# A change to a kernel

A Trainium2 kernel in Tile for eight cores. Each change is traced through the code before it is run; then its result is given, and at the end why.

## The inputs

From the reference program:

~~~python
D_MODEL = 1024
BATCH = 1
SEQ = 1024
DEPTH = 2
GRID_W = 64
CTX_LEN = 256
HEAD_DIM = 64
NA_HEADS = 6
NA_DIM = NA_HEADS * HEAD_DIM
NA_ROWS = 8
NA_COLS = 16
NA_QBLOCK = 16
NA_KSPAN = 32
HG_HEADS = 6
HG_DK = 64
HG_DV = 64
HG_DIM = HG_HEADS * HG_DV
HG_CHUNK = 64
CONV_DIM = 256
CONV_WIDTH = 3
MIX_DIM = NA_DIM + HG_DIM + CONV_DIM
N_EXPERTS = 16
EXPERT_DIM = 512
EC_CAPACITY_FACTOR = 2
ROPE_BASE = 10000.0
NORM_EPS = 1e-6
N_MOD = 6
kernel_name = 'hybrid_na_hgrn2_shortconv_ecmoe_dit'
_drawn_inputs = setup_float32
def setup_float32(seed: int = 0) -> dict:
    key = jax.random.key(0)
    ks = jax.random.split(key, 20)
    nrm = jax.random.normal
    d = D_MODEL
    in_cols = sum(_in_sizes())
    return {
        'x': nrm(ks[0], (BATCH, SEQ, d), jnp.float32),
        'c': nrm(ks[1], (BATCH, d), jnp.float32),
        'ctx': nrm(ks[2], (BATCH, CTX_LEN, d), jnp.float32),
        'c_ctx': nrm(ks[3], (d,), jnp.float32),
        'w_mod': nrm(ks[4], (DEPTH, d, N_MOD * d), jnp.float32) * (0.5 * d ** -0.5),
        'b_mod': 0.02 * nrm(ks[5], (DEPTH, N_MOD * d), jnp.float32),
        'norm1_w': 1.0 + 0.1 * nrm(ks[6], (DEPTH, d), jnp.float32),
        'w_in': nrm(ks[7], (DEPTH, d, in_cols), jnp.float32) * d ** -0.5,
        'na_q_norm': 1.0 + 0.1 * nrm(ks[8], (DEPTH, HEAD_DIM), jnp.float32),
        'na_k_norm': 1.0 + 0.1 * nrm(ks[9], (DEPTH, HEAD_DIM), jnp.float32),
        'na_rpb': 0.5 * nrm(ks[10], (DEPTH, NA_HEADS, 2 * NA_ROWS - 1, 2 * NA_COLS - 1), jnp.float32),
        'hg_lb_logits': nrm(ks[11], (2, DEPTH, HG_HEADS * HG_DK), jnp.float32),
        'hg_norm': 1.0 + 0.1 * nrm(ks[12], (DEPTH, HG_DV), jnp.float32),
        'conv_w': nrm(ks[13], (DEPTH, CONV_WIDTH, CONV_DIM), jnp.float32) * CONV_WIDTH ** -0.5,
        'w_out': nrm(ks[14], (DEPTH, MIX_DIM, d), jnp.float32) * MIX_DIM ** -0.5,
        'norm2_w': 1.0 + 0.1 * nrm(ks[15], (DEPTH, d), jnp.float32),
        'w_router': nrm(ks[16], (DEPTH, d, N_EXPERTS), jnp.float32) * d ** -0.5,
        'w_exp_gate': nrm(ks[17], (DEPTH, N_EXPERTS, d, EXPERT_DIM), jnp.float32) * d ** -0.5,
        'w_exp_up': nrm(ks[18], (DEPTH, N_EXPERTS, d, EXPERT_DIM), jnp.float32) * d ** -0.5,
        'w_exp_down': nrm(ks[19], (DEPTH, N_EXPERTS, EXPERT_DIM, d), jnp.float32) * EXPERT_DIM ** -0.5,
    }
def setup_float32(seed=0):
    import zlib
    import numpy as np
    out = dict(_drawn_inputs(seed))
    spreads = {}
    factors = {'ctx': 2.939, 'na_q_norm': 8.0, 'na_k_norm': 8.0, 'na_rpb': 6.267, 'hg_norm': 3.305}
    for name, (base, spread) in spreads.items():
        noise = np.random.default_rng([zlib.crc32(name.encode()), seed]).standard_normal(out[name].shape)
        drawn = base * np.exp(spread * noise) if base else spread * noise
        out[name] = jnp.asarray(drawn.astype(out[name].dtype))
    for name, factor in factors.items():
        out[name] = (out[name] * factor).astype(out[name].dtype)
    return out
def setup_inputs():
    return {k: jnp.asarray(v).astype(jnp.bfloat16) for k, v in setup_float32(0).items()}
~~~

## The kernel

This version passes the check below. Parts that the changes do not touch are left out, as marked.

~~~python
import numpy as np
import ml_dtypes
import concourse.bass as bass
from concourse import mybir
BF = mybir.dt.bfloat16
F32 = mybir.dt.float32
AF = mybir.ActivationFunctionType
ALU = mybir.AluOpType
AX = mybir.AxisListType
G8 = [list(range(8))]
T, C, TC = 128, 32, 160
RB = 4
NEG = -1e30
FMIN = float(np.exp(-9.0))
def _tap(nc, name, ap):
    pass
def input_shard_spec():
    a = ("core_a", "core_b", "hbm")
    return {
        "x": (None, a, None),
        "ctx": (None, a, None),
        "w_mod": (None, None, a),
        "b_mod": (None, a),
        "w_exp_gate": (None, a, None, None),
        "w_exp_up": (None, a, None, None),
        "w_exp_down": (None, a, None, None),
    }
def _tables():
    t = {}
    eye = np.eye(128, dtype=np.float32)
    rot = np.zeros((128, 128), np.float32)
# ... lines 32 to 35 left out
        rot[src, m] = -1.0 if blk % 2 == 0 else 1.0
    bones = np.kron(np.eye(2), np.ones((64, 64))).astype(np.float32) / 64.0
# ... lines 38 to 43 left out
    iota = np.tile(np.arange(128, dtype=np.float32), (128, 1))
    thr = np.where(s[None, :] < s[:, None], -1e-37, 0.0).astype(np.float32)
    flip = np.kron(np.eye(2), np.eye(64)[::-1]).astype(np.float32)
    t["cbf"] = np.concatenate([eye, bones, gm.reshape(128, -1), iota, thr, flip], axis=1).astype(ml_dtypes.bfloat16)
    rst = np.ones((128, 960), np.float32)
    rst[:, ::32] = 0
    cnt = np.tile(128.0 * (7 - np.arange(8, dtype=np.float32)), (128, 1))
# ... lines 51 to 53 left out
    pc = np.zeros((8, 128, 320 + 192), np.float32)
    nam = np.full((8, 128, 10, 64), NEG, np.float32)
# ... lines 56 to 72 left out
        kb = min(max(c - 2, 0), 3)
# ... lines 74 to 83 left out
def kernel(tc, ins, outs):
    nc = tc.nc
    V, S, Gp, PE = nc.vector, nc.scalar, nc.gpsimd, nc.tensor
    tabs = {k: nc.inline_tensor(v, name="tab_" + k) for k, v in _tables().items()}
    pid = nc.partition_id()
    kb = (0xFE40 >> (pid * 2)) % 4
    def exch(items):
        with tc.collective(replica_groups=G8, shared_outs=[it[0] for it in items], sems=len(items)) as cc:
            incs = []
            for sem, (o, i, kind, pat) in zip(cc.sems, items):
                incs.append(cc.remote_dma_broadcast_einops(o, i, remote_sem=sem, **{kind: pat}))
            for sem, inc, it in zip(cc.sems, incs, items):
                cc.wait_inc(sem, inc, acquire=[it[0]])
    from contextlib import ExitStack
    es = ExitStack()
    with es:
        cp = es.enter_context(tc.sbuf_pool(name="cp", bufs=1))
        wp = es.enter_context(tc.sbuf_pool(name="wp", bufs=1))
        xp = es.enter_context(tc.sbuf_pool(name="xp", bufs=1))
        ps = es.enter_context(tc.psum_pool(name="ps", bufs=1))
        def b1(shape=(128, 512), dt=F32):
            return ps.tile(list(shape), dt, name="b1", tag="b1", bufs=4)
        def b2(shape=(128, 1024), dt=F32):
            return ps.tile(list(shape), dt, name="b2", tag="b2", bufs=2)
        cvec = cp.tile([128, 2, 8], BF, name="cvec")
        nc.sync.dma_start(out=cvec[:, 0], in_=ins["c"][0].rearrange("(p k) -> p k", k=8))
        nc.sync.dma_start(out=cvec[:, 1], in_=ins["c_ctx"][:].rearrange("(p k) -> p k", k=8))
        def ring(src, gate=None):
            w = wp.tile([128, 8, 384], BF, name="win", tag="win", bufs=RB)
            n = src.shape[2]
            if gate is not None:
                Gp.tensor_copy(w[0:1, 0, 0:1], gate)
            nc.sync.dma_start(out=w[:, :, 0:n], in_=src)
            return w
        def load_wm(l):
            v_ = ins["w_mod"][l].rearrange("(p k) n -> p k n", k=8)
            return [ring(v_[:, :, 384 * hf:384 * hf + 384]) for hf in range(2)]
        WORD = [1, 0, 2, 4, 5, 6, 3, 8, 9, 7]
        def load_win(l, gate=None, g0=0):
            v_ = ins["w_in"][l].rearrange("(p k) n -> p k n", k=8)
            return {ci: ring(v_[:, :, ci * 384:(ci + 1) * 384], gate if g0 <= i < RB else None) for i, ci in enumerate(WORD)}
        def load_wo(l):
            v_ = ins["w_out"][l].rearrange("(b p) n -> p b n", p=128)
            return [(ring(v_[:, :, n0:n1]), n0, n1) for n0, n1 in ((0, 384), (384, 768), (768, 1024))]
        def adaln(l, wms, pool):
            bm_ = pool.tile([2, 1024], BF, name="bm", tag="xnb", bufs=2)
            bm = bm_[:, 0:768]
            nc.scalar.dma_start(out=bm, in_=ins["b_mod"][l:l + 1, :].to_broadcast([2, 768]))
            pm = b2()
            for hf in range(2):
                for k in range(8):
                    PE.matmul(pm[0:2, 512 * hf:512 * hf + 384], lhsT=csil[:, :, k], rhs=wms[hf][:, k], start=(k == 0), stop=(k == 7), skip_group_check=True)
            mm_ = pool.tile([2, 1024], F32, name="mm", tag="r4", bufs=2)
            mm = mm_[:, 0:768]
            V.tensor_tensor(mm.rearrange("p (h f) -> p h f", h=2), pm[0:2].rearrange("p (h f) -> p h f", h=2)[:, :, 0:384], bm.rearrange("p (h f) -> p h f", h=2), ALU.add)
            gt = cp.tile([2, 8, 1], F32, name="mgate", tag="mgate")
            exch([(modd[l][:].rearrange("a (r n) -> a r n", r=8), mm, "repeat", "R a n -> S a R n"),
                  (gt[:], mm[:, 0:1], "repeat", "R a n -> S a R n")])
            mcd.append(gt[:].rearrange("a r n -> a (r n)"))
        cf = cp.tile([128, 256 + 8], F32, name="cf")
        nc.scalar.dma_start(out=cf[:], in_=tabs["cf"][:])
        mcd = []
        wm0 = load_wm(0)
        x_l = cp.tile([128, 1024], F32, name="x_l")
        x_c = cp.tile([32, 1024], F32, name="x_c")
        mp = tc.sbuf_pool(name="mp", bufs=1)
        mpp = mp.__enter__()
        xb = mpp.tile([128, 1024], BF, name="xb")
        xcb = mpp.tile([32, 1024], BF, name="xcb")
        nc.sync.dma_start(out=xb[:], in_=ins["x"][0])
        nc.sync.dma_start(out=xcb[:], in_=ins["ctx"][0])
        V.tensor_copy(x_l[:], xb[:])
        Gp.tensor_copy(x_c[:], xcb[:])
        modd = [nc.dram_tensor("modd%d" % l, [2, 6144], F32) for l in range(2)]
        csil = cp.tile([128, 2, 8], BF, name="csil")
        warm = cp.tile([128, 1], F32, name="warm")
        V.memset(warm[:], 0.0)
        S.activation(warm[:], warm[:], AF.Tanh)
        nhalf = cp.tile([128, 1], F32, name="nhalf")
        V.memset(nhalf[:], -0.5)
        eps = cp.tile([128, 1], F32, name="eps")
        V.memset(eps[:], 1e-6)
        def sigmoid_(out, in_):
            S.activation(out, in_, AF.Tanh, scale=0.5)
            V.tensor_scalar(out, out, 0.5, 0.5, ALU.mult, ALU.add)
        def rstd_(out, in_, scale):
            V.tensor_scalar(out, in_, scale, 1e-6, ALU.mult, ALU.add)
            Gp.tensor_tensor(out, out, nhalf[0:out.shape[0]].to_broadcast(list(out.shape)), ALU.pow)
        csg = cp.tile([128, 2, 8], F32, name="csg")
        sigmoid_(csg[:], cvec[:])
        V.tensor_tensor(csil[:], csg[:], cvec[:], ALU.mult)
        adaln(0, wm0, mpp)
        mcs = []
        def load_mc(l, eng):
            mc = cp.tile([128, 2, 6, 8], F32, name="mc", tag="mc", bufs=2)
            for v in range(2):
                eng.dma_start(out=mc[:, v], in_=modd[l][v].rearrange("(s p k) -> p s k", s=6, k=8))
            mcs.append(mc)
        wins = {0: load_win(0, mcd[0][0:1, 0:1], RB - 2)}
        load_mc(0, nc.sync)
        cbf = cp.tile([128, 3136], BF, name="cbf")
        nc.scalar.dma_start(out=cbf[:], in_=tabs["cbf"][:])
        identb, bones = cbf[:, 0:128], cbf[:, 128:256]
        gmask = cbf[:, 256:256 + 1536]
        iota, thr, flip = cbf[:, 1792:1920], cbf[:, 1920:2048], cbf[:, 2048:2176]
        bones1 = cp.tile([128, 1], BF, name="bones1")
        V.memset(bones1[:], 1.0)
        identf, rot, rst = cf[:, 0:128], cf[:, 128:256], cbf[:, 2176:3136]
        pcs = cp.tile([128, 512], F32, name="pcs")
        nc.scalar.dma_start(out=pcs[:], in_=tabs["pc"][bass.ds(pid, 1)].rearrange("a p f -> (a p) f"))
        cosT, sinT = pcs[:, 0:160], pcs[:, 160:320]
        segm = pcs[:, 320:512].rearrange("p (g d s) -> p g d s", g=2, d=6)
        rp = nc.dram_tensor("rp", [2, 6, 26, 128], BF)
        zt = mpp.tile([12, 26 * 128], BF, name="zt")
        V.memset(zt[:], 0.0)
        for l in range(2):
            nc.scalar.dma_start(out=zt[6 * l:6 * l + 6].rearrange("h (r q) -> h r q", r=26)[:, 2:17, 48:79], in_=ins["na_rpb"][l])
        nc.scalar.dma_start(out=rp[:].rearrange("l h r q -> (l h) (r q)"), in_=zt[:])
        rel1 = (0x02444468 >> (pid * 4)) % 16
        nam = cp.tile([128, 640], BF, name="nam")
        nc.scalar.dma_start(out=nam[:], in_=tabs["nam"][bass.ds(pid, 1)].rearrange("a p f -> (a p) f"))
        lg = mpp.tile([128, 2, 2, 3], BF, name="lg")
        with nc.allow_non_contiguous_dma("small"):
            for d_ in range(2):
                for l in range(2):
                    nc.scalar.dma_start(out=lg[:, d_, l], in_=ins["hg_lb_logits"][d_, l].rearrange("(b p) -> p b", p=128))
        lbd = mpp.tile([128, 6], F32, name="lbd")
        V.tensor_tensor(lbd[:].rearrange("p (d b) -> p d b", d=2), lg[:, :, 1], lg[:, :, 0], ALU.subtract)
        lb = cp.tile([128, 6], F32, name="lb")
        sigmoid_(lb[:], lbd[:])
        omlb = cp.tile([128, 6], F32, name="omlb")
        V.tensor_scalar(omlb[:], lb[:], -0.5, 0.5, ALU.mult, ALU.add)
        V.tensor_tensor(lb[:], lb[:], omlb[:], ALU.add)
        mp.__exit__(None, None, None)
        khat = cp.tile([128, 6, 4, 160], BF, name="khat")
        qbd = cp.tile([128, 6, 5, 4, 2, 8], BF, name="qbd")
        vbd = cp.tile([128, 6, 4, 64], BF, name="vbd")
        zp = cp.tile([128, 2, 164], BF, name="zp")
        zed = cp.tile([128, 10, 8], BF, name="zed")
        for z in (khat, qbd, zp):
            V.memset(z[:], 0.0)
        for z in (vbd, zed):
            Gp.memset(z[:], 0.0)
        for l in range(2):
            last = l == 1
            nt = T if last else TC
            lp = es.enter_context(tc.sbuf_pool(name="lp%d" % l, bufs=1)) if False else None
            mc = mcs[l]
            nw = cp.tile([128, 2, 8], BF, name="nw")
            nc.scalar.dma_start(out=nw[:, 0], in_=ins["norm1_w"][l].rearrange("(p k) -> p k", k=8))
            nc.scalar.dma_start(out=nw[:, 1], in_=ins["norm2_w"][l].rearrange("(p k) -> p k", k=8))
            aco = cp.tile([128, 2, 2, 8], F32, name="aco")
            for n in range(2):
                for v in range(2):
                    V.scalar_tensor_tensor(aco[:, n, v], mc[:, v, 3 * n + 1], 1.0, nw[:, n], ALU.add, ALU.mult)
            def gate_rows(pool, n):
                lo = 2048 + 3072 * n
                gr = pool.tile([128, 1024], F32, name="gr", tag="r4", bufs=2)
                nc.scalar.dma_start(out=gr[:], in_=modd[l][0:1, lo:lo + 1024].to_broadcast([128, 1024]))
                if last:
                    return gr, None
                grc = pool.tile([32, 1024], F32, name="grc", tag="r4", bufs=2)
                nc.scalar.dma_start(out=grc[:], in_=modd[l][1:2, lo:lo + 1024].to_broadcast([32, 1024]))
                return gr, grc
            qkw = cp.tile([128, 2], BF, name="qkw")
            cw = cp.tile([128, 3, 2], BF, name="cw")
            with nc.allow_non_contiguous_dma("small"):
# ... lines 251 to 253 left out
                for j in range(3):
                    nc.scalar.dma_start(out=cw[:, j], in_=ins["conv_w"][l, j].rearrange("(b p) -> p b", p=128))
            hgw = cp.tile([128, 64], BF, name="hgw")
            nc.scalar.dma_start(out=hgw[:], in_=ins["hg_norm"][l:l + 1, :].to_broadcast([128, 64]))
            Gp.tensor_scalar(hgw[:], hgw[:], 0.5, None, ALU.mult)
            rw = cp.tile([128, 2, 128], F32, name="rw")
            cosw = cp.tile([128, 2, 160], F32, name="cosw")
            for n in range(2):
                V.tensor_scalar(rw[:, n], rot, qkw[:, n:n + 1], None, ALU.mult)
                V.tensor_scalar(cosw[:, n], cosT, qkw[:, n:n + 1], None, ALU.mult)
            ex, exd = [], []
            for e in range(2):
                ex.append((xp.tile([128, 8, 512], BF, name="wg%d" % e), xp.tile([128, 8, 512], BF, name="wu%d" % e)))
            with tc.sbuf_pool(name="ap%d" % l, bufs=1) as ap:
                wos = load_wo(l)
                if not last:
                    wm1 = load_wm(1)
                bias = ap.tile([128, 6, 640], BF, name="bias")
                for h3 in range(2):
                    toe = ap.tile([128, 3, 640], BF, name="toe", tag="X")
                    for hf in range(2):
                        for hi in range(3):
                            v_ = bass.AP(rp[:].tensor, (6 * l + 3 * h3 + hi) * 26 * 128, [[1, 64], [128, 26], [1, 64]])
                            nc.sync.dma_start(out=toe[64 * hf:64 * hf + 64, hi].rearrange("p (j q) -> p j q", j=10), in_=v_[:, bass.ds(rel1 + (1 - hf), 10), :])
                    V.scalar_tensor_tensor(bias[:, 3 * h3:3 * h3 + 3], toe[:], 8.0, nam[:].unsqueeze(1).to_broadcast([128, 3, 640]), ALU.mult, ALU.add)
                def norm_T(xt, np_, col0, n, v, outs_):
                    xn = ap.tile([128, 1024], F32, name="xn", tag="r4", bufs=2)
                    ss = ap.tile([128, 1], F32, name="ss", tag="ss", bufs=2)
                    S.activation(xn[0:np_], xt[:], AF.Square, accum_out=ss[0:np_])
                    rstd_(ss[0:np_], ss[0:np_], 1.0 / 1024)
                    V.tensor_scalar(xn[0:np_], xt[:], ss[0:np_], None, ALU.mult)
                    for kk in range(2):
                        pt = b1()
                        for k4 in range(4):
                            k = kk * 4 + k4
                            PE.transpose(pt[:, k4 * np_:(k4 + 1) * np_], xn[0:np_, k::8], identf[0:np_, 0:np_])
                        for k4 in range(4):
                            k = kk * 4 + k4
                            src = pt[:, k4 * np_:(k4 + 1) * np_]
                            dst = outs_[:, k, col0:col0 + np_]
                            if k % 2:
                                V.tensor_scalar(dst, src, aco[:, n, v, k:k + 1], mc[:, v, 3 * n, k:k + 1], ALU.mult, ALU.add)
                            else:
                                S.activation(dst, src, AF.Identity, scale=aco[:, n, v, k:k + 1], bias=mc[:, v, 3 * n, k:k + 1])
                    return xn
                hT = ap.tile([128, 8, 160], BF, name="hT")
                norm_T(x_l, 128, 0, 0, 0, hT)
                norm_T(x_c, 32, 128, 0, 1, hT)
                _tap(nc, "hT%d" % l, hT[:])
                def pfeat(ci, out):
                    w = wins[l][ci]
                    for b in range(3):
                        for k in range(8):
                            PE.matmul(out[:, b * 160:(b + 1) * 160], lhsT=w[:, k, b * 128:(b + 1) * 128], rhs=hT[:, k, :], start=(k == 0), stop=(k == 7), skip_group_check=True)
                def ptok(ci):
                    w = wins[l][ci]
                    pl, pc_ = b1(), b1()
                    for k in range(8):
                        PE.matmul(pl[:, 0:384], lhsT=hT[:, k, 0:128], rhs=w[:, k, :], start=(k == 0), stop=(k == 7))
                    for k in range(8):
                        PE.matmul(pc_[0:32, 0:384], lhsT=hT[:, k, 128:160], rhs=w[:, k, :], start=(k == 0), stop=(k == 7))
                    return pl, pc_
                raw = ap.tile([128, 6, 160], F32, name="raw", tag="f960", bufs=4)
                sq = ap.tile([128, 6, 160], BF, name="sq", tag="h960", bufs=2)
# ... lines 318 to 326 left out
                rs = ap.tile([128, 2, 480], F32, name="rs", tag="f960", bufs=4)
                S.activation(rs[:], pms[:].rearrange("p (n f) -> p n f", n=2)[:, :, 0:480], AF.Ln, bias=eps[:])
                S.activation(rs[:], rs[:], AF.Exp, scale=-0.5)
                t2 = ap.tile([128, 2, 3, 160], F32, name="t2", tag="f960", bufs=4)
# ... lines 331 to 334 left out
                qkT = ap.tile([128, 6, 160], BF, name="qkT")
# ... lines 336 to 338 left out
                v_l = ap.tile([128, 384], BF, name="v_l", tag="v_l")
                v_c = ap.tile([32, 384], BF, name="v_c", tag="v_c")
                S.activation(v_l[:], pl[:, 0:384], AF.Copy)
                V.tensor_copy(v_c[:], pc_[0:32, 0:384])
                kall = ap.tile([128, 3, 1024], BF, name="kall", tag="k6", bufs=2)
                kct = ap.tile([128, 3, 256], BF, name="kct")
                vall = ap.tile([128, 8, 384], BF, name="vall", tag="k6", bufs=2)
                vcd = nc.dram_tensor("vcd%d" % l, [256, 384], BF)
# ... lines 347 to 352 left out
                vct = ap.tile([128, 2, 384], BF, name="vct")
                nc.gpsimd.dma_start(out=vct[:], in_=vcd[:].rearrange("(j p) f -> p j f", p=128))
                kwin = ap.tile([128, 3, 640], BF, name="kwin")
                vwin = ap.tile([128, 5, 384], BF, name="vwin")
# ... lines 357 to 362 left out
                gl = ap.tile([128, 960], F32, name="gl", tag="f960", bufs=4)
                sg = ap.tile([128, 960], F32, name="sg", tag="f960", bufs=4)
                S.activation(sg[:].rearrange("p (d f) -> p d f", d=2), zz, AF.Tanh, scale=0.5)
                kk_ = ap.tile([128, 960], BF, name="kk", tag="kk")
# ... lines 367 to 374 left out
                pp = ap.tile([128, 960], F32, name="pp", tag="f960", bufs=4)
                V.tensor_tensor_scan(pp[:], rst, gl[:], 0.0, ALU.mult, ALU.add)
                ee = ap.tile([128, 960], F32, name="ee", tag="f960", bufs=4)
# ... lines 378 to 380 left out
                i_l = ap.tile([128, 384], BF, name="i_l")
                i_c = ap.tile([32, 384], BF, name="i_c")
# ... lines 383 to 388 left out
                hq = ap.tile([128, 480], BF, name="hq")
                S.activation(hq[:], ph[:, 0:480], AF.Copy, scale=0.125)
                def v32(t_, d_):
                    return t_[:, 480 * d_:480 * d_ + 480].rearrange("p (c s) -> p c s", s=32)
                k4 = kk_[:].rearrange("p (d c s) -> p d c s", d=6, c=5)
                for d_ in range(2):
                    X = ap.tile([128, 1200], F32, name="X", tag="X")
                    Y = ap.tile([128, 1200], BF, name="Y", tag="Y")
# ... lines 397 to 419 left out
                xq = ap.tile([128, 960], F32, name="xq", tag="f960", bufs=4)
# ... lines 421 to 423 left out
                qe = ap.tile([128, 960], BF, name="qe", tag="h960", bufs=2)
# ... lines 425 to 432 left out
                xi = ap.tile([128, 960], F32, name="xi", tag="f960", bufs=4)
                V.tensor_tensor(v32(xi, 0), tot[0].to_broadcast([128, 15, 32]), v32(pp, 0), ALU.subtract)
                Gp.tensor_tensor(v32(xi, 1), tot[1].to_broadcast([128, 15, 32]), v32(ee, 1), ALU.subtract)
                qin = ap.tile([128, 960], BF, name="qin")
                kbr = ap.tile([128, 960], BF, name="kbr", tag="h960", bufs=2)
# ... lines 438 to 443 left out
                tch = ap.tile([128, 6, 5], F32, name="tch")
                V.tensor_copy(tch[:].rearrange("p d c -> p (d c)"), pp[:].rearrange("p (c s) -> p c s", s=32)[:, :, 31])
                dch = ap.tile([128, 6, 5], F32, name="dch")
                S.activation(dch[:], tch[:], AF.Exp)
                pcl = ap.tile([128, 6, 4], F32, name="pcl")
# ... lines 449 to 452 left out
                lam = ap.tile([128, 6, 2], F32, name="lam")
# ... lines 454 to 457 left out
                qc = ap.tile([128, 6, 4, 32], BF, name="qc")
# ... lines 459 to 464 left out
                kl = ap.tile([128, 6, 128], BF, name="kl")
                kc = ap.tile([32, 6, 128], BF, name="kc")
                V.tensor_copy(kl[:], ptl[:])
                S.activation(kc[:], ptc[0:32], AF.Copy)
                kv = ap.tile([128, 6, 4, 64], F32, name="kv", tag="k6", bufs=2)
# ... lines 470 to 476 left out
                summ = ap.tile([128, 2, 6, 64], BF, name="summ", tag="summ")
# ... lines 478 to 483 left out
                slb = ap.tile([128, 6, 3, 64], BF, name="slb")
# ... lines 485 to 493 left out
                kvall = [ap.tile([128, 8, 6, 64], BF, name="kva%d" % g_, tag="k6", bufs=2) for g_ in range(2)]
                laall = ap.tile([128, 8, 6, 2], F32, name="laall")
# ... lines 496 to 507 left out
                u_s = ap.tile([128, 2, 160], BF, name="u_s")
                bg = ap.tile([128, 2, 160], BF, name="bg")
# ... lines 510 to 514 left out
                zs = ap.tile([128, 2, 4], BF, name="zs")
                for i, col in enumerate((1, 128, 131, 162)):
                    Gp.tensor_copy(zs[:, :, i], zp[:, :, col])
                zrcv = ap.tile([128, 8, 8], BF, name="zrcv")
                exch([(zrcv[:], zs[:].rearrange("p b i -> p (b i)"), "repeat", "R p f -> S p R f")])
                V.tensor_copy(zed[:, 1:9], zrcv[:])
                zsel = ap.tile([128, 3, 2, 4], BF, name="zsel")
# ... lines 522 to 524 left out
                mixT = ap.tile([128, 8, 160], BF, name="mixT")
                for b in range(2):
                    ya = ap.tile([128, 162], F32, name="ya", tag="ya", bufs=2)
# ... lines 528 to 534 left out
                for np_, p in ((128, pl), (32, pc_)) if not last else ((128, pl),):
                    sgm = ap.tile([128, 384], F32, name="sgm", tag="sgm", bufs=2)
                    S.activation(sgm[0:np_], p[0:np_, 0:384], AF.Tanh, scale=0.5)
                    V.scalar_tensor_tensor(sgm[0:np_], sgm[0:np_], 1.0, p[0:np_, 0:384], ALU.add, ALU.mult)
                    gs = ap.tile([128, 6, 64], F32, name="gs%d" % np_, tag="gs%d" % np_)
                    Gp.tensor_tensor(gs[0:np_], sgm[0:np_].rearrange("p (h v) -> p h v", h=6), hgw[0:np_].unsqueeze(1).to_broadcast([np_, 6, 64]), ALU.mult)
                    gsil.append(gs)
                ptb = ap.tile([128, 6, 2, 128], BF, name="ptb")
# ... lines 543 to 551 left out
                if not last:
# ... lines 553 to 557 left out
                    ptcc_ = ap.tile([32, 384], BF, name="ptcc", tag="v_c")
                    ptcc = ptcc_[:].rearrange("p (d t) -> p d t", t=32)
                    V.tensor_tensor(ptcc, pscc[0:32, 0:384].rearrange("p (d t) -> p d t", t=32), gmask[0:32].rearrange("p (d t) -> p d t", t=128)[:, :, 0:32], ALU.mult)
                def core_state(tg):
                    wl = ap.tile([128, 6, 16], F32, name="wl", tag="wl", bufs=2)
# ... lines 563 to 566 left out
                    w2 = ap.tile([128, 6, 16], F32, name="w2", tag="w2", bufs=2)
                    V.tensor_copy(w2[:], wl[:])
                    for st in (1, 2, 4, 8):
                        w3 = ap.tile([128, 6, 16], F32, name="w3", tag="w3", bufs=2)
# ... lines 571 to 573 left out
                    we = ap.tile([128, 6, 16], F32, name="we", tag="we", bufs=2)
# ... lines 575 to 578 left out
                    wb = ap.tile([128, 6, 16], BF, name="wb", tag="wb", bufs=2)
# ... lines 580 to 582 left out
                    for d_ in range(2):
                        q3 = slice(3 * d_, 3 * d_ + 3)
                        plan = ((0, 8 if d_ == 0 else 0), (1, 0 if d_ == 0 else 8)) if tg == 0 else ((1, 0 if d_ == 0 else 8),)
                        for gi, (g_, pos) in enumerate(plan):
                            wk = ap.tile([128, 8, 3, 64], BF, name="wk", tag="f960", bufs=4)
# ... lines 588 to 591 left out
                    sc = ap.tile([128, 6, 64], BF, name="sc%d" % tg, tag="v_l" if tg == 0 else "sc1")
# ... lines 593 to 597 left out
                mixk = ap.tile([128, 768], BF, name="mixk", tag="summ")
                mixc = ap.tile([32, 768], BF, name="mixc")
# ... lines 600 to 630 left out
                for np_, p, mx, gs in outs_o:
                    y1 = ap.tile([128, 6, 64], F32, name="y1", tag="sgm", bufs=2)
# ... lines 633 to 636 left out
                    ms = ap.tile([128, 6], F32, name="ms", tag="ms", bufs=2)
# ... lines 638 to 643 left out
                sums = ap.tile([128, 6], F32, name="sums")
                for h in range(6):
# ... lines 646 to 654 left out
                    nm = ap.tile([128, 1], F32, name="nm", tag="nm", bufs=3)
                    V.tensor_reduce(nm[:], sp[:, 0:896], AX.X, ALU.max)
                    V.tensor_scalar(nm[:], nm[:], -0.125, None, ALU.mult)
                    pb = ap.tile([128, 896], BF, name="pb", tag="pb", bufs=2)
# ... lines 659 to 662 left out
                    pt = ap.tile([128, 7, 128], BF, name="pt", tag="pt", bufs=2)
# ... lines 664 to 670 left out
                rsm = ap.tile([128, 6], F32, name="rsm")
# ... lines 672 to 674 left out
                if not last:
                    pco = b1()
                    for hs in ((0, 1, 2, 3), (4, 5)):
# ... lines 678 to 683 left out
                        nm = ap.tile([128, 1], F32, name="nmc", tag="nm", bufs=3)
                        V.tensor_reduce(nm[0:n_], sp[0:n_, 0:256], AX.X, ALU.max)
                        V.tensor_scalar(nm[0:n_], nm[0:n_], -0.125, None, ALU.mult)
                        pb = ap.tile([128, 256], BF, name="pbc", tag="pbc", bufs=2)
                        sm = ap.tile([128, 1], F32, name="smc", tag="smc", bufs=2)
# ... lines 689 to 694 left out
                        pt = ap.tile([128, 2, 128], BF, name="ptc_", tag="ptc_", bufs=2)
# ... lines 696 to 710 left out
                for np_, c0, xt, gt in ((128, 0, x_l, gr), (32, 128, x_c, grc)) if not last else ((128, 0, x_l, gr),):
                    for w, n0, n1 in wos:
# ... lines 713 to 715 left out
                        tm = ap.tile([128, 384], F32, name="tm", tag="sgm", bufs=2)
                        V.tensor_tensor(tm[0:np_, 0:n1 - n0], po2[0:np_, 0:n1 - n0], gt[0:np_, n0:n1], ALU.mult)
                        Gp.tensor_tensor(xt[0:np_, n0:n1], xt[0:np_, n0:n1], tm[0:np_, 0:n1 - n0], ALU.add)
                _tap(nc, "xa%d" % l, x_l[:])
            with tc.sbuf_pool(name="ep%d" % l, bufs=1) as ap:
                for e in range(2):
                    wd = ap.tile([128, 4, 1024], BF, name="wd%d" % e)
                    exd.append(wd)
                if not last:
                    adaln(1, wm1, ap)
                    load_mc(1, nc.sync)
                wrb = ap.tile([128, 8, 16], BF, name="wrb")
                nc.scalar.dma_start(out=wrb[:], in_=ins["w_router"][l].rearrange("(p k) e -> p k e", k=8))
                wr = ap.tile([128, 8, 16], F32, name="wr")
                Gp.tensor_copy(wr[:], wrb[:])
                rs16 = ap.tile([128, 2048], F32, name="rs16")
                h2 = ap.tile([128, 8, 160], F32, name="h2")
                groups = [(0, 128, x_l, 8, 128), (1, 32, x_c, 2, 32)] if not last else [(0, 128, x_l, 8, 128)]
                st = {}
                ltm = ap.tile([128, 2, 3584], BF, name="ltm", tag="ysnd")
                cnt = cf[:, 256:264]
                ones = bones1
                xall = ap.tile([128, 8, 1024], BF, name="xall", tag="big")
                xcall = ap.tile([128, 2, 1024], BF, name="xcall", tag="xcall")
                for v, np_, xt, nj, cap in groups:
                    xn = norm_T(xt, np_, 128 * v, 1, v, h2) if False else None
                    xn = ap.tile([128, 1024], F32, name="xn", tag="r4", bufs=2)
                    ss = ap.tile([128, 1], F32, name="ss", tag="ss", bufs=2)
# ... lines 744 to 746 left out
                    xnb = ap.tile([128, 1024], BF, name="xnb", tag="xnb", bufs=2)
# ... lines 748 to 753 left out
                    else:
                        xcd = nc.dram_tensor("xcd%d" % l, [256, 1024], BF)
# ... lines 756 to 774 left out
                    mxr = ap.tile([128, 1], F32, name="mxr", tag="mxr", bufs=2)
                    V.tensor_reduce(mxr[0:np_], plg[0:np_, 0:16], AX.X, ALU.max)
                    V.tensor_scalar(mxr[0:np_], mxr[0:np_], -1.0, None, ALU.mult)
                    af = ap.tile([128, 16], F32, name="af%d" % v)
                    smr = ap.tile([128, 1], F32, name="smr", tag="smr", bufs=2)
# ... lines 780 to 782 left out
                    aw = ap.tile([128, nj, 2], F32, name="aw%d" % v)
                    if v == 0:
                        exch([(aw[:], af[:].rearrange("p (s e) -> p s e", s=8), "rearrange", "R p S e -> S p R e")])
                    else:
                        acd = nc.dram_tensor("acd%d" % l, [256, 2], F32)
# ... lines 788 to 795 left out
                    at = ap.tile([16, 128], F32, name="at", tag="at", bufs=2)
                    V.tensor_copy(at[0:2 * nj], pat[0:2 * nj, 0:128])
                    row = rs16[:, 0:2048].rearrange("p (e t) -> p e t", e=2) if v == 0 else ap.tile([128, 2, n_], F32, name="row1")
# ... lines 799 to 805 left out
                    rk = ap.tile([128, 3, 2, nj], F32, name="rk%d" % v)
                    V.memset(rk[:, 1], 0.0)
                    prk = b1((128, 2 * nj))
                    for e in range(2):
                        for j in range(nj):
                            col = aw[:, j, e:e + 1]
                            jd = ap.tile([128, 128], BF, name="jd", tag="jd", bufs=2)
# ... lines 813 to 825 left out
                    oh = ap.tile([128, nj, 2, cap], BF, name="oh%d" % v)
# ... lines 827 to 829 left out
                    ahl = ap.tile([128, nj, 2, 2], BF, name="ahl%d" % v)
# ... lines 831 to 836 left out
                    vl = ap.tile([128, 2], F32, name="vl%d" % v)
                    V.tensor_reduce(vl[0:cap], pvl[0:cap, 0:4].rearrange("p (e i) -> p e i", e=2), AX.X, ALU.add)
                    V.tensor_scalar(vl[0:cap], vl[0:cap], 0.5, None, ALU.mult)
                    gt_ = ap.tile([128, 2, nj, 128], BF, name="gt%d" % v)
# ... lines 841 to 846 left out
                xg = ap.tile([128, 8, 2, 160], BF, name="xg")
# ... lines 848 to 868 left out
                hid = ap.tile([128, 2, 4, 160], BF, name="hid")
                for e in range(2):
                    (wg, wu), wd = ex[e], exd[e]
                    for f2 in range(2):
# ... lines 873 to 878 left out
                        sgf = ap.tile([128, 320], F32, name="sgf", tag="sgf", bufs=2)
# ... lines 880 to 884 left out
                    for v in st:
                        oh, gt_, vl, np_, nj, cap = st[v]
                        ye = ap.tile([128, 1024], BF, name="ye%d_%d" % (v, e))
# ... lines 888 to 893 left out
                ysnd = ap.tile([128, 8, 1024], BF, name="ysnd", tag="ysnd")
                yrcv = ap.tile([128, 2, 8, 512], BF, name="yrcv", tag="big")
# ... lines 896 to 907 left out
                for hf in range(2):
# ... lines 909 to 912 left out
                    tm = ap.tile([128, 512], F32, name="tm", tag="tm", bufs=1)
# ... lines 914 to 916 left out
                if not last:
                    oh, gt_, vl, np_, nj, cap = st[1]
                    ycs = ap.tile([128, 2, 1024], BF, name="ycs", tag="xcall")
                    ycd = nc.dram_tensor("ycd%d" % l, [256, 1024], BF)
# ... lines 921 to 928 left out
                    ycr = ap.tile([32, 8, 1024], BF, name="ycr", tag="big")
                    exch([(ycr[:], ycd[:], "rearrange", "R (S p) f -> S p R f")])
                    for hf in range(2):
# ... lines 932 to 935 left out
                        tm = ap.tile([128, 512], F32, name="tm", tag="tm", bufs=1)
# ... lines 937 to 939 left out
                else:
                    xo = ap.tile([128, 1024], BF, name="xo", tag="xnb", bufs=2)
                    xf = ap.tile([128, 8, 1024], BF, name="xf", tag="ysnd")
# ... lines 943 to 946 left out
~~~

## The check

Each version is built for the chip and then run in the instruction-level simulator with its race detector on. The run must end, and the outputs must be finite and agree with the reference within bounds. A version can fail by a data race, a semaphore race, a deadlock, NaN or inf, wrong values, a read of memory that it has not written, or a refusal by the build. The simulator fills memory that was never written with NaN and refuses most reads of bytes that still belong to an earlier tile. Tile gives a tile its slot at its first write; tiles of one tag take their slots in the order in which the code first writes them, while other ready work may be reordered; a deadlock over slots is found when the kernel is built.

## Change 1, to the kernel above

~~~diff
--- before.py
+++ after.py
@@ -105,9 +105,47 @@
             return ps.tile(list(shape), dt, name="b1", tag="b1", bufs=4)
         def b2(shape=(128, 1024), dt=F32):
             return ps.tile(list(shape), dt, name="b2", tag="b2", bufs=2)
+        modd = [nc.dram_tensor("modd%d" % l, [2, 6144], F32) for l in range(2)]
         cvec = cp.tile([128, 2, 8], BF, name="cvec")
-        nc.sync.dma_start(out=cvec[:, 0], in_=ins["c"][0].rearrange("(p k) -> p k", k=8))
-        nc.sync.dma_start(out=cvec[:, 1], in_=ins["c_ctx"][:].rearrange("(p k) -> p k", k=8))
+        csil = cp.tile([128, 2, 8], BF, name="csil")
+        csg = cp.tile([128, 2, 8], F32, name="csg")
+        cf = cp.tile([128, 256 + 8], F32, name="cf")
+        cbf = cp.tile([128, 3136], BF, name="cbf")
+        pcs = cp.tile([128, 512], F32, name="pcs")
+        nam = cp.tile([128, 640], BF, name="nam")
+        x_l = cp.tile([128, 1024], F32, name="x_l")
+        x_c = cp.tile([32, 1024], F32, name="x_c")
+        warm = cp.tile([128, 1], F32, name="warm")
+        nhalf = cp.tile([128, 1], F32, name="nhalf")
+        eps = cp.tile([128, 1], F32, name="eps")
+        bones1 = cp.tile([128, 1], BF, name="bones1")
+        lb = cp.tile([128, 6], F32, name="lb")
+        omlb = cp.tile([128, 6], F32, name="omlb")
+        khat = cp.tile([128, 6, 4, 160], BF, name="khat")
+        qbd = cp.tile([128, 6, 5, 4, 2, 8], BF, name="qbd")
+        vbd = cp.tile([128, 6, 4, 64], BF, name="vbd")
+        zp = cp.tile([128, 2, 164], BF, name="zp")
+        zed = cp.tile([128, 10, 8], BF, name="zed")
+        identb, bones = cbf[:, 0:128], cbf[:, 128:256]
+        gmask = cbf[:, 256:256 + 1536]
+        iota, thr, flip = cbf[:, 1792:1920], cbf[:, 1920:2048], cbf[:, 2048:2176]
+        identf, rot, rst = cf[:, 0:128], cf[:, 128:256], cbf[:, 2176:3136]
+        cosT, sinT = pcs[:, 0:160], pcs[:, 160:320]
+        segm = pcs[:, 320:512].rearrange("p (g d s) -> p g d s", g=2, d=6)
+        rel1 = (0x02444468 >> (pid * 4)) % 16
+        rp = nc.dram_tensor("rp", [2, 6, 26, 128], BF)
+        mcd, mcs = [], []
+        def sigmoid_(out, in_):
+            S.activation(out, in_, AF.Tanh, scale=0.5)
+            V.tensor_scalar(out, out, 0.5, 0.5, ALU.mult, ALU.add)
+        def rstd_(out, in_, scale):
+            V.tensor_scalar(out, in_, scale, 1e-6, ALU.mult, ALU.add)
+            Gp.tensor_tensor(out, out, nhalf[0:out.shape[0]].to_broadcast(list(out.shape)), ALU.pow)
+        def load_mc(l, eng):
+            mc = cp.tile([128, 2, 6, 8], F32, name="mc", tag="mc", bufs=2)
+            for v in range(2):
+                eng.dma_start(out=mc[:, v], in_=modd[l][v].rearrange("(s p k) -> p s k", s=6, k=8))
+            mcs.append(mc)
         def ring(src, gate=None):
             w = wp.tile([128, 8, 384], BF, name="win", tag="win", bufs=RB)
             n = src.shape[2]
@@ -119,9 +157,12 @@
             v_ = ins["w_mod"][l].rearrange("(p k) n -> p k n", k=8)
             return [ring(v_[:, :, 384 * hf:384 * hf + 384]) for hf in range(2)]
         WORD = [1, 0, 2, 4, 5, 6, 3, 8, 9, 7]
-        def load_win(l, gate=None, g0=0):
+        def load_win(l, gate=None, i0=0, i1=10, out=None):
             v_ = ins["w_in"][l].rearrange("(p k) n -> p k n", k=8)
-            return {ci: ring(v_[:, :, ci * 384:(ci + 1) * 384], gate if g0 <= i < RB else None) for i, ci in enumerate(WORD)}
+            out = {} if out is None else out
+            for i, ci in list(enumerate(WORD))[i0:i1]:
+                out[ci] = ring(v_[:, :, ci * 384:(ci + 1) * 384], gate if i < RB else None)
+            return out
         def load_wo(l):
             v_ = ins["w_out"][l].rearrange("(b p) n -> p b n", p=128)
             return [(ring(v_[:, :, n0:n1]), n0, n1) for n0, n1 in ((0, 384), (384, 768), (768, 1024))]
@@ -136,94 +177,64 @@
             mm_ = pool.tile([2, 1024], F32, name="mm", tag="r4", bufs=2)
             mm = mm_[:, 0:768]
             V.tensor_tensor(mm.rearrange("p (h f) -> p h f", h=2), pm[0:2].rearrange("p (h f) -> p h f", h=2)[:, :, 0:384], bm.rearrange("p (h f) -> p h f", h=2), ALU.add)
-            gt = cp.tile([2, 8, 1], F32, name="mgate", tag="mgate")
-            exch([(modd[l][:].rearrange("a (r n) -> a r n", r=8), mm, "repeat", "R a n -> S a R n"),
-                  (gt[:], mm[:, 0:1], "repeat", "R a n -> S a R n")])
-            mcd.append(gt[:].rearrange("a r n -> a (r n)"))
-        cf = cp.tile([128, 256 + 8], F32, name="cf")
-        nc.scalar.dma_start(out=cf[:], in_=tabs["cf"][:])
-        mcd = []
-        wm0 = load_wm(0)
-        x_l = cp.tile([128, 1024], F32, name="x_l")
-        x_c = cp.tile([32, 1024], F32, name="x_c")
-        mp = tc.sbuf_pool(name="mp", bufs=1)
+            exch([(modd[l][:].rearrange("a (r n) -> a r n", r=8), mm, "repeat", "R a n -> S a R n")])
+        ET = mybir.EngineType
+        mp = tc.sbuf_pool(name="mp", bufs=1, reuse_waits="tile")
         mpp = mp.__enter__()
         xb = mpp.tile([128, 1024], BF, name="xb")
         xcb = mpp.tile([32, 1024], BF, name="xcb")
-        nc.sync.dma_start(out=xb[:], in_=ins["x"][0])
-        nc.sync.dma_start(out=xcb[:], in_=ins["ctx"][0])
-        V.tensor_copy(x_l[:], xb[:])
-        Gp.tensor_copy(x_c[:], xcb[:])
-        modd = [nc.dram_tensor("modd%d" % l, [2, 6144], F32) for l in range(2)]
-        csil = cp.tile([128, 2, 8], BF, name="csil")
-        warm = cp.tile([128, 1], F32, name="warm")
-        V.memset(warm[:], 0.0)
-        S.activation(warm[:], warm[:], AF.Tanh)
-        nhalf = cp.tile([128, 1], F32, name="nhalf")
-        V.memset(nhalf[:], -0.5)
-        eps = cp.tile([128, 1], F32, name="eps")
-        V.memset(eps[:], 1e-6)
-        def sigmoid_(out, in_):
-            S.activation(out, in_, AF.Tanh, scale=0.5)
-            V.tensor_scalar(out, out, 0.5, 0.5, ALU.mult, ALU.add)
-        def rstd_(out, in_, scale):
-            V.tensor_scalar(out, in_, scale, 1e-6, ALU.mult, ALU.add)
-            Gp.tensor_tensor(out, out, nhalf[0:out.shape[0]].to_broadcast(list(out.shape)), ALU.pow)
-        csg = cp.tile([128, 2, 8], F32, name="csg")
-        sigmoid_(csg[:], cvec[:])
-        V.tensor_tensor(csil[:], csg[:], cvec[:], ALU.mult)
-        adaln(0, wm0, mpp)
-        mcs = []
-        def load_mc(l, eng):
-            mc = cp.tile([128, 2, 6, 8], F32, name="mc", tag="mc", bufs=2)
-            for v in range(2):
-                eng.dma_start(out=mc[:, v], in_=modd[l][v].rearrange("(s p k) -> p s k", s=6, k=8))
-            mcs.append(mc)
-        wins = {0: load_win(0, mcd[0][0:1, 0:1], RB - 2)}
-        load_mc(0, nc.sync)
-        cbf = cp.tile([128, 3136], BF, name="cbf")
-        nc.scalar.dma_start(out=cbf[:], in_=tabs["cbf"][:])
-        identb, bones = cbf[:, 0:128], cbf[:, 128:256]
-        gmask = cbf[:, 256:256 + 1536]
-        iota, thr, flip = cbf[:, 1792:1920], cbf[:, 1920:2048], cbf[:, 2048:2176]
-        bones1 = cp.tile([128, 1], BF, name="bones1")
-        V.memset(bones1[:], 1.0)
-        identf, rot, rst = cf[:, 0:128], cf[:, 128:256], cbf[:, 2176:3136]
-        pcs = cp.tile([128, 512], F32, name="pcs")
-        nc.scalar.dma_start(out=pcs[:], in_=tabs["pc"][bass.ds(pid, 1)].rearrange("a p f -> (a p) f"))
-        cosT, sinT = pcs[:, 0:160], pcs[:, 160:320]
-        segm = pcs[:, 320:512].rearrange("p (g d s) -> p g d s", g=2, d=6)
-        rp = nc.dram_tensor("rp", [2, 6, 26, 128], BF)
         zt = mpp.tile([12, 26 * 128], BF, name="zt")
-        V.memset(zt[:], 0.0)
-        for l in range(2):
-            nc.scalar.dma_start(out=zt[6 * l:6 * l + 6].rearrange("h (r q) -> h r q", r=26)[:, 2:17, 48:79], in_=ins["na_rpb"][l])
-        nc.scalar.dma_start(out=rp[:].rearrange("l h r q -> (l h) (r q)"), in_=zt[:])
-        rel1 = (0x02444468 >> (pid * 4)) % 16
-        nam = cp.tile([128, 640], BF, name="nam")
+        lg = mpp.tile([128, 2, 2, 3], BF, name="lg")
+        lbd = mpp.tile([128, 6], F32, name="lbd")
+        xn0 = mpp.tile([128, 1024], F32, name="xn0")
+        xn0c = mpp.tile([32, 1024], F32, name="xn0c")
+        ss0 = mpp.tile([128, 2], F32, name="ss0")
+        with tc.manual_schedule(engines={ET.SP, ET.Activation, ET.DVE, ET.Pool, ET.PE}):
+            nc.sync.dma_start(out=cvec[:, 0], in_=ins["c"][0].rearrange("(p k) -> p k", k=8))
+            nc.sync.dma_start(out=cvec[:, 1], in_=ins["c_ctx"][:].rearrange("(p k) -> p k", k=8))
+            wm0 = load_wm(0)
+            nc.sync.dma_start(out=xb[:], in_=ins["x"][0])
+            nc.sync.dma_start(out=xcb[:], in_=ins["ctx"][0])
+            nc.scalar.dma_start(out=cf[:], in_=tabs["cf"][:])
+            V.memset(warm[:], 0.0)
+            V.memset(nhalf[:], -0.5)
+            V.memset(eps[:], 1e-6)
+            V.memset(bones1[:], 1.0)
+            S.activation(warm[:], warm[:], AF.Tanh)
+            sigmoid_(csg[:], cvec[:])
+            V.tensor_tensor(csil[:], csg[:], cvec[:], ALU.mult)
+            V.memset(zt[:], 0.0)
+            for z in (qbd, zp, zed):
+                V.memset(z[:], 0.0)
+            for z in (vbd, khat):
+                Gp.memset(z[:], 0.0)
+            V.tensor_copy(x_l[:], xb[:])
+            V.tensor_copy(x_c[:], xcb[:])
+            for l in range(2):
+                nc.scalar.dma_start(out=zt[6 * l:6 * l + 6].rearrange("h (r q) -> h r q", r=26)[:, 2:17, 48:79], in_=ins["na_rpb"][l])
+            S.activation(xn0[:], x_l[:], AF.Square, accum_out=ss0[:, 0:1])
+            S.activation(xn0c[:], x_c[:], AF.Square, accum_out=ss0[0:32, 1:2])
+            rstd_(ss0[:, 0:1], ss0[:, 0:1], 1.0 / 1024)
+            rstd_(ss0[0:32, 1:2], ss0[0:32, 1:2], 1.0 / 1024)
+            V.tensor_scalar(xn0[:], x_l[:], ss0[:, 0:1], None, ALU.mult)
+            V.tensor_scalar(xn0c[:], x_c[:], ss0[0:32, 1:2], None, ALU.mult)
+            wins = {0: load_win(0, None, 0, 2)}
+            adaln(0, wm0, mpp)
+            load_mc(0, nc.sync)
+            load_win(0, None, 2, RB, wins[0])
+            nc.scalar.dma_start(out=cbf[:], in_=tabs["cbf"][:])
+            nc.scalar.dma_start(out=pcs[:], in_=tabs["pc"][bass.ds(pid, 1)].rearrange("a p f -> (a p) f"))
+            nc.scalar.dma_start(out=rp[:].rearrange("l h r q -> (l h) (r q)"), in_=zt[:])
+        load_win(0, None, RB, 10, wins[0])
         nc.scalar.dma_start(out=nam[:], in_=tabs["nam"][bass.ds(pid, 1)].rearrange("a p f -> (a p) f"))
-        lg = mpp.tile([128, 2, 2, 3], BF, name="lg")
         with nc.allow_non_contiguous_dma("small"):
             for d_ in range(2):
                 for l in range(2):
                     nc.scalar.dma_start(out=lg[:, d_, l], in_=ins["hg_lb_logits"][d_, l].rearrange("(b p) -> p b", p=128))
-        lbd = mpp.tile([128, 6], F32, name="lbd")
         V.tensor_tensor(lbd[:].rearrange("p (d b) -> p d b", d=2), lg[:, :, 1], lg[:, :, 0], ALU.subtract)
-        lb = cp.tile([128, 6], F32, name="lb")
         sigmoid_(lb[:], lbd[:])
-        omlb = cp.tile([128, 6], F32, name="omlb")
         V.tensor_scalar(omlb[:], lb[:], -0.5, 0.5, ALU.mult, ALU.add)
         V.tensor_tensor(lb[:], lb[:], omlb[:], ALU.add)
-        mp.__exit__(None, None, None)
-        khat = cp.tile([128, 6, 4, 160], BF, name="khat")
-        qbd = cp.tile([128, 6, 5, 4, 2, 8], BF, name="qbd")
-        vbd = cp.tile([128, 6, 4, 64], BF, name="vbd")
-        zp = cp.tile([128, 2, 164], BF, name="zp")
-        zed = cp.tile([128, 10, 8], BF, name="zed")
-        for z in (khat, qbd, zp):
-            V.memset(z[:], 0.0)
-        for z in (vbd, zed):
-            Gp.memset(z[:], 0.0)
         for l in range(2):
             last = l == 1
             nt = T if last else TC
@@ -264,7 +275,7 @@
             ex, exd = [], []
             for e in range(2):
                 ex.append((xp.tile([128, 8, 512], BF, name="wg%d" % e), xp.tile([128, 8, 512], BF, name="wu%d" % e)))
-            with tc.sbuf_pool(name="ap%d" % l, bufs=1) as ap:
+            with tc.sbuf_pool(name="ap%d" % l, bufs=1, reuse_waits="tile") as ap:
                 wos = load_wo(l)
                 if not last:
                     wm1 = load_wm(1)
@@ -276,12 +287,13 @@
                             v_ = bass.AP(rp[:].tensor, (6 * l + 3 * h3 + hi) * 26 * 128, [[1, 64], [128, 26], [1, 64]])
                             nc.sync.dma_start(out=toe[64 * hf:64 * hf + 64, hi].rearrange("p (j q) -> p j q", j=10), in_=v_[:, bass.ds(rel1 + (1 - hf), 10), :])
                     V.scalar_tensor_tensor(bias[:, 3 * h3:3 * h3 + 3], toe[:], 8.0, nam[:].unsqueeze(1).to_broadcast([128, 3, 640]), ALU.mult, ALU.add)
-                def norm_T(xt, np_, col0, n, v, outs_):
-                    xn = ap.tile([128, 1024], F32, name="xn", tag="r4", bufs=2)
-                    ss = ap.tile([128, 1], F32, name="ss", tag="ss", bufs=2)
-                    S.activation(xn[0:np_], xt[:], AF.Square, accum_out=ss[0:np_])
-                    rstd_(ss[0:np_], ss[0:np_], 1.0 / 1024)
-                    V.tensor_scalar(xn[0:np_], xt[:], ss[0:np_], None, ALU.mult)
+                def norm_T(xt, np_, col0, n, v, outs_, xn=None):
+                    if xn is None:
+                        xn = ap.tile([128, 1024], F32, name="xn", tag="r4", bufs=2)
+                        ss = ap.tile([128, 1], F32, name="ss", tag="ss", bufs=2)
+                        S.activation(xn[0:np_], xt[:], AF.Square, accum_out=ss[0:np_])
+                        rstd_(ss[0:np_], ss[0:np_], 1.0 / 1024)
+                        V.tensor_scalar(xn[0:np_], xt[:], ss[0:np_], None, ALU.mult)
                     for kk in range(2):
                         pt = b1()
                         for k4 in range(4):
@@ -297,8 +309,10 @@
                                 S.activation(dst, src, AF.Identity, scale=aco[:, n, v, k:k + 1], bias=mc[:, v, 3 * n, k:k + 1])
                     return xn
                 hT = ap.tile([128, 8, 160], BF, name="hT")
-                norm_T(x_l, 128, 0, 0, 0, hT)
-                norm_T(x_c, 32, 128, 0, 1, hT)
+                norm_T(x_l, 128, 0, 0, 0, hT, None if l else xn0)
+                norm_T(x_c, 32, 128, 0, 1, hT, None if l else xn0c)
+                if l == 0:
+                    mp.__exit__(None, None, None)
                 _tap(nc, "hT%d" % l, hT[:])
                 def pfeat(ci, out):
                     w = wins[l][ci]
@@ -717,7 +731,7 @@
                         V.tensor_tensor(tm[0:np_, 0:n1 - n0], po2[0:np_, 0:n1 - n0], gt[0:np_, n0:n1], ALU.mult)
                         Gp.tensor_tensor(xt[0:np_, n0:n1], xt[0:np_, n0:n1], tm[0:np_, 0:n1 - n0], ALU.add)
                 _tap(nc, "xa%d" % l, x_l[:])
-            with tc.sbuf_pool(name="ep%d" % l, bufs=1) as ap:
+            with tc.sbuf_pool(name="ep%d" % l, bufs=1, reuse_waits="tile") as ap:
                 for e in range(2):
                     wd = ap.tile([128, 4, 1024], BF, name="wd%d" % e)
                     exd.append(wd)
~~~

### Trace

1. The diff, in order.
 - Many `cp` tiles, `modd`, `rp`, the views and the helpers move up. `mcd, mcs` become empty lists.
 - `load_win` takes `i0, i1, out` in place of `g0`.
 - `adaln` loses `gt` ("mgate"), the second exchange item and `mcd.append`.
 - `mp` gets `reuse_waits="tile"` and the tiles `xn0`, `xn0c`, `ss0`.
 - The start runs inside `tc.manual_schedule` on five engines. The layer-0 square, rstd and scale move there.
 - `khat` is zeroed on Pool, and `zed` and the copy to `x_c` go to DVE.
 - `ap` and `ep` get `reuse_waits="tile"`.
 - `norm_T` accepts a ready `xn`.
 - `mp.__exit__` moves behind the layer-0 `norm_T` calls, inside `ap0`.

2. Ring tag "win", `RB = 4`, [128, 8, 384] BF = 6144 bytes per slot. First writes in order: `wm0` takes slots 0 and 1; `load_win(0, None, 0, 2)` takes 2 and 3 (ci 1 and 0); `load_win(0, None, 2, RB, wins[0])` takes 0 and 1 (ci 2 and 4). Those last two wait for the 16 matmuls of `adaln`, which need `csil` and `wm0`, both earlier in the order. Ci 5 and later lie outside the manual block and wait for projections that read ci 1 first. `out` is filled in place, so `wins[0]` ends with all ten keys: 2 + 2 + 6.

3. Can the fixed order deadlock?
 - SP: cvec, two wm0, xb, xcb, two win, (exchange), mc, two win. The mc load waits for the exchange, which needs `mm` from DVE, and that needs PE on wm0. Nothing there needs win 2 or 3.
 - ACT: cf, warm, tanh of cvec, zt DMAs, two squares, bm, cbf, pcs, rp. The zt DMAs need the DVE memset of `zt`. That memset stands behind the sigmoid affine and `csil`, which need ACT's tanh, issued before the zt DMAs.
 - DVE: the x copies need xb and xcb, which SP issues before any wait on a slot. The first rstd affine needs the square on ACT, ahead of `bm`. The scale needs Pool's `pow`.
 - Pool: two memsets, two pows, then the collective. Each pow needs the affine and `nhalf`, both from DVE and both earlier there.
 - PE: only `adaln`.
 No edge points backward, so these queues have no cycle.

4. Does dropping the gate lose an order? What layer 0 no longer issues is `Gp.tensor_copy(w[0:1, 0, 0:1], gate)`, a one-element write that the DMA then overwrote. It carried timing, not data. The `mc` contents are ordered by `cc.wait_inc(..., acquire=[it[0]])` on `modd[l]`, which remains, with `sems=len(items)` = 1 and one increment. This exchange has one item, so no second item can fill its count.

5. Could the emptied `mcd` be read later? The printed lines read it only in the removed `mcd[0][0:1, 0:1]`. The call that loads `wins[1]` is in a left-out line; it is unchanged, so it cannot be checked for `g0` or `mcd[1]`. Either would stop the build, but nothing printed shows it.

6. Moved normalisation. `xn0` gets the squares as scratch with `ss0[:, 0:1]` as the sum, then is overwritten by `x_l * ss0`. `xn0c` is [32, 1024] and uses `ss0[0:32, 1:2]`. Rows 32 to 127 of column 1 are never written and never read. `nhalf` is set before `pow`. In layer 0 `norm_T` transposes `xn[0:np_, k::8]` for k = 0 to 7: 128 columns each, source rows 128 or 32, with `identf` from the loaded `cf`. In layer 1 `None if l` takes the old path from the updated `x_l`; `x_c` is called there too and still exists. The values equal the old ones. The Trainium skill's page on VectorE warns that the drain does not make a same-engine read after write safe; these are tile accesses, so the generated semaphores cover the affine, pow and scale chain.

7. Other first reads. `cbf`, `pcs` and `nam` are named early but loaded before the loop reads `rst`, `cosT` and `nam`. `rp` is written from `zt` after the memset and both zt DMAs, and `toe` reads it afterwards. `lg` is filled before `lbd`. `khat` and `vbd` are BF SBUF memsets on Pool, `zed` one on DVE: all legal, no PSUM involved. `bones1`, `eps` and `csil` are each written before their uses.

8. `mp` now lives beside the start of `ap0`. Its bytes per partition: xb 2048, xcb 2048, zt 6656, xn0 4096, xn0c 4096, bm 2 x 2048, mm 2 x 4096, small about 100: about 31300. The printed `cp` tiles come to about 38000, `wp` is 24576, `xp` is 32768. Printed `ap` tags: bias 7680, X 4800, r4 8192, f960 15360, k6 12288, h960 3840 and the rest, about 116400. Without `mp` the sum is about 211800; the Trainium skill's page on SBUF leaves about 208 KiB = 212992. With the whole of `mp` added the sum is about 243000.

9. Must both be whole at once? Before `mp.__exit__`, `ap0` has named only bias, toe (X) and hT: below 23500 bytes. At that point 38000 + 24576 + 32768 + 31300 + 23500 is about 150100, which fits. Tags named later can take the released 31300 if ranges are assigned as tags appear. The old code already let `cp` grow after `mp` opened and again after it closed. If `ap0` instead reserves one full range on entry, there is no space and the build refuses. The printed lines do not decide between these; `reuse_waits="tile"` on exactly these pools fits the first.

10. If bytes of `mp` are reused, who still reads them? Among others, `xn0` and `xn0c` by the transposes, `zt` by the rp DMA, `lg` by the subtract, `lbd` by the tanh, `mm` by the exchange. All are tracked accesses of tiles, and the exit stands after the last transposes in code. New owners wait for each tile's release. Those readers depend on nothing allocated later in `ap0`: the transposes need `b1`, whose slots are freed by writes into `hT`, already named.

11. Weighing. Data, order and semaphores close. The leading risk is a refusal for space or for the out-of-order exit; behind it a hidden use of `mcd`. The riskiest new access is the layer-0 transpose of `xn0` from `mp` inside `ap0`, closed by `mp.__exit__` standing after both `norm_T` calls. The forecast is a pass, with a build refusal as the main alternative.

Verdict before the run: it passes the check (chance of passing: 69 in 100).

### Result

The version was refused by the build.

~~~text
ValueError: Not enough space for pool "ap0" with 114.0625 kb per partition, max_allocated=0 in MemoryType.SB. There was 84.125 kb per partition left
Pool allocated at kernel.py:307
~~~

## Trying a fix

Steps 8 and 9 name this refusal as the alternative: "ap0" reserves all 114.0625 kb while `mp` is open, and only 84.125 kb remain. `mp` holds about 30.6 kb, so it must close first; `xn0` and `xn0c` need other bytes, and idle `xp` slots have them.

~~~diff
--- before.py
+++ after.py
@@ -180,6 +180,6 @@
             exch([(modd[l][:].rearrange("a (r n) -> a r n", r=8), mm, "repeat", "R a n -> S a R n")])
         ET = mybir.EngineType
-        mp = tc.sbuf_pool(name="mp", bufs=1, reuse_waits="tile")
-        mpp = mp.__enter__()
+        mp = es.enter_context(ExitStack())
+        mpp = mp.enter_context(tc.sbuf_pool(name="mp", bufs=1, reuse_waits="tile"))
         xb = mpp.tile([128, 1024], BF, name="xb")
         xcb = mpp.tile([32, 1024], BF, name="xcb")
@@ -187,6 +187,6 @@
         lg = mpp.tile([128, 2, 2, 3], BF, name="lg")
         lbd = mpp.tile([128, 6], F32, name="lbd")
-        xn0 = mpp.tile([128, 1024], F32, name="xn0")
-        xn0c = mpp.tile([32, 1024], F32, name="xn0c")
+        xn0 = xp.tile([128, 1024], F32, name="xn0", tag="wg0")
+        xn0c = xp.tile([32, 1024], F32, name="xn0c", tag="wu0")
         ss0 = mpp.tile([128, 2], F32, name="ss0")
         with tc.manual_schedule(engines={ET.SP, ET.Activation, ET.DVE, ET.Pool, ET.PE}):
@@ -236,4 +236,5 @@
         V.tensor_scalar(omlb[:], lb[:], -0.5, 0.5, ALU.mult, ALU.add)
         V.tensor_tensor(lb[:], lb[:], omlb[:], ALU.add)
+        mp.close()
         for l in range(2):
             last = l == 1
@@ -275,5 +276,5 @@
             ex, exd = [], []
             for e in range(2):
-                ex.append((xp.tile([128, 8, 512], BF, name="wg%d" % e), xp.tile([128, 8, 512], BF, name="wu%d" % e)))
+                ex.append((xp.tile([128, 8, 512], BF, name="wg%d" % e, tag="wg%d" % e), xp.tile([128, 8, 512], BF, name="wu%d" % e, tag="wu%d" % e)))
             with tc.sbuf_pool(name="ap%d" % l, bufs=1, reuse_waits="tile") as ap:
                 wos = load_wo(l)
@@ -312,6 +313,4 @@
                 norm_T(x_l, 128, 0, 0, 0, hT, None if l else xn0)
                 norm_T(x_c, 32, 128, 0, 1, hT, None if l else xn0c)
-                if l == 0:
-                    mp.__exit__(None, None, None)
                 _tap(nc, "hT%d" % l, hT[:])
                 def pfeat(ci, out):
~~~

Closing `mp` before `ap0` opens returns 31328 bytes, so about 114.72 kb stand against 114.0625 kb. The 4096-byte rows fit the 8192-byte slots of `wg0` and `wu0`, whose weights are first written after the layer-0 `norm_T` calls, since no line before them is left out. Their loads wait for transposes that need nothing from `xp`. The margin is about 0.66 kb; a left-out use of `mcd`, or a fault in the manual block, is the remaining risk. Chance of passing: 76 in 100.

The patched version passed the check.

The pass confirms that closing `mp` before `ap0` cures the space fault; it was not run on a chip. The loads into `wg0` and `wu0` stand in left-out lines; they must wait for the layer-0 transposes. "returns 31328 bytes" is false: the close frees 23136, and retagging saves 8192. "no line before them is left out" is false: lines 251 to 253 are, before `ex.append`. "need nothing from `xp`" is false: the transposes read `xn0` and `xn0c` there.

## Why change 1 failed

A pool is charged its whole size on opening, while every other open pool keeps its own; the tiles named before a later exit do not count alone. The refusal itself shows this, since it charges `ap0` in full. Before the change `mp.__exit__(None, None, None)` stood ahead of the layer loop, so the two pools were never open together.

On a chip. The build refuses this version, so no program exists and nothing reaches a chip.

The trace in hindsight. Step 9 went wrong. It named both readings but leaned to ranges "assigned as tags appear" and counted only "below 23500 bytes" for `ap0` before the exit. It let `reuse_waits="tile"` decide, though `ap0` is charged in full with that argument in place. No printed line supported incremental placement. That `cp` gains tiles after `mp` opens fits a size gathered over all of a pool's tiles, and so points to a total for `ap0` too.

Step 8 already had the answer: about 243000 bytes against about 208 KiB. The refusal implies about 126700 + 116800, or about 243500, so the estimate was close. The move of the exit past the opening of `ap0` was the sign to use that sum.

Step 11 named a refusal for space or for the out-of-order exit as the leading risk, yet still forecast a pass. The hidden use of `mcd` feared in step 5 does not stop the patched version, which keeps the same removals. Whether the out-of-order exit alone would be refused is not run.

To carry over. When a change lets two pools be open at the same time, as by moving one's exit past the opening of the other, add the full sizes of both, with every tag times its `bufs`, to the pools already open, and compare with the SBUF limit. Do not count only the tiles named before the exit.
